# A change to a kernel

A Trainium2 kernel in raw Bass. Each change is traced through the code before it is run; then its result is given, and at the end why.

## The inputs

From the reference program:

~~~python
D_MODEL = 2048
BATCH = 1
SEQ = 256
DEPTH = 1
EPS = 1e-6
ROPE_THETA = 10000.0
Q_BLOCK = 128
MLA_HEADS = 8
MLA_Q_RANK = 768
MLA_KV_RANK = 512
MLA_NOPE = 128
MLA_ROPE = 64
MLA_V = 128
MLA_QK = MLA_NOPE + MLA_ROPE
DIFF_HEADS = 8
DIFF_HD = 64
DIFF_VD = 2 * DIFF_HD
PEER_HEADS = 8
PEER_NKEYS = 128
PEER_EXPERTS = PEER_NKEYS * PEER_NKEYS
PEER_QDIM = 256
PEER_HALF = PEER_QDIM // 2
PEER_TOPK = 16
PEER_CHUNK = 128
OFF_CQ = 0
OFF_CKV = OFF_CQ + MLA_Q_RANK
OFF_KR = OFF_CKV + MLA_KV_RANK
OFF_DQ = OFF_KR + MLA_ROPE
OFF_DK = OFF_DQ + DIFF_HEADS * 2 * DIFF_HD
OFF_DV = OFF_DK + DIFF_HEADS * 2 * DIFF_HD
OFF_GATE = OFF_DV + DIFF_HEADS * DIFF_VD
IN_COLS = OFF_GATE + 2 * D_MODEL
DEPTH_2 = 2
RET_HEADS = 4
RET_HEAD_DIM = D_MODEL // 2 // RET_HEADS
RET_WIDTH = RET_HEADS * RET_HEAD_DIM
CONV_WIDTH = D_MODEL - RET_WIDTH
CONV_K = 3
RET_CHUNK = 128
EVEN_IN = 4 * RET_WIDTH + 4 * CONV_WIDTH
ATTN_HEAD_DIM = 64
ATTN_Q_HEADS = D_MODEL // ATTN_HEAD_DIM
WINDOW = 128
def setup_inputs(seed=0):
    out = dict(first_inputs(seed))
    for name, value in second_inputs(seed + 1).items():
        if name != "x":
            out[name + "_2"] = value
    return out
def setup_inputs(seed=0):
    import zlib
    import numpy as np
    out = dict(_drawn_inputs(seed))
    spreads = {}
    factors = {'b_gate': 4.206,
     'g_cq': 5.305,
     'g_ckv': 3.95,
     'od_norm_w_2': 8.0,
     'od_q_norm_w_2': 8.0,
     'od_k_norm_w_2': 8.0,
     'od_sinks_2': 56.242}
    for name, (base, spread) in spreads.items():
        noise = np.random.default_rng([zlib.crc32(name.encode()), seed]).standard_normal(out[name].shape)
        drawn = base * np.exp(spread * noise) if base else spread * noise
        out[name] = __import__('jax').numpy.asarray(drawn.astype(out[name].dtype))
    for name, factor in factors.items():
        out[name] = (out[name] * factor).astype(out[name].dtype)
    return out
~~~

## The kernel

This version passes the check below. Parts that the changes do not touch are left out, as marked.

~~~python
from contextlib import ExitStack
import concourse.bass as bass
from concourse import mybir
import numpy as np
P = 128
T = 256
D = 2048
F32, F32R, U32 = mybir.dt.float32, mybir.dt.float32r, mybir.dt.uint32
ALU, ACT, AX = mybir.AluOpType, mybir.ActivationFunctionType, mybir.AxisListType
EPS = 1e-6
RAW_SLOTS = 4
SPLIT_SLOTS = 2
BLOCK = 1024
# ... lines 14 to 17 left out
QR, KVR = 768, 512
# ... lines 19 to 27 left out
FIRST = {}
_n = 0
for _name, _count in STREAM:
    FIRST[_name] = _n
    _n += _count
N_BLOCKS = _n
GEMMS = {"w_narrow": (1, 8), "w_att": (8, 8), "w_gate": (8, 8), "w_uq": (3, 3), "w_ukv": (4, 2), "w_oa": (4, 4),
         "w_ob": (4, 4), "w_out": (4, 8), "w_qp": (4, 8), "w_ein": (16, 8), "w_eout": (4, 8), "w_oin": (9, 8),
         "w_oout": (4, 8)}
N_EXPERT_TILES = 128
# ... lines 38 to 41 left out
for _name, _ in STREAM:
    FIRST_CHUNK[_name] = _n
    _n += GEMMS[_name][0] if _name in GEMMS else (N_EXPERT_TILES if _name == "w_u" else 0)
class Count:
    def __init__(self):
        self.n = 0
# ... lines 48 to 54 stand in the diff
        def sem(name):
            return ctx.enter_context(nc.semaphore(name))
# ... lines 57 to 63 left out
        hall = sb("hall", 32768)
# ... lines 65 to 74 left out
        eps = sb("eps", 1)
        ss = sb("ss", 2)
        root = sb("root", 16)
        rstd = sb("rstd", 16)
# ... lines 79 to 83 left out
        def at(kb, *shape):
            n = 1
            for s in shape:
                n *= s
            o = int(kb * 256)
            v = hall[:, o:o + n]
            if len(shape) == 2:
                v = v.rearrange("p (a b) -> p a b", a=shape[0])
            if len(shape) == 3:
                v = v.rearrange("p (a b c) -> p a b c", a=shape[0], b=shape[1])
            return v
        X = at(0, 2, D)
        KV = at(0, 2, 2048)
        MERGED = at(0, 2, D)
        CQV = at(16, 2, 1344)
# ... lines 99 to 106 left out
        JUNK = at(115.5, 2048)
# ... lines 108 to 111 left out
        G1 = at(94.5, D)
        B_GATE = at(94.5, 4096)
        G_CQ, G_CKV = at(110.5, QR), at(113.5, KVR)
# ... lines 115 to 146 left out
        GALL = at(0, N_EXPERT_TILES, T)
        X3 = at(0, 2, D)
# ... lines 149 to 155 left out
        ST = [at(104 + 1.5 * k, 384) for k in range(2)]
# ... lines 157 to 162 stand in the diff
        T3 = at(52, 20, T)
# ... lines 164 to 176 left out
        bank = [ctx.enter_context(nc.psum_tensor(f"bank{b}", [P, 512], F32)) for b in range(8)]
        raw_loaded = [sem(f"raw_loaded{s}") for s in range(RAW_SLOTS)]
        hi_ready = sem("hi_ready")
        lo_ready = sem("lo_ready")
        block_used = sem("block_used")
        chunk_out = sem("chunk_out")
        turned = sem("turned")
        turn_hi = sem("turn_hi")
        turn_out = sem("turn_out")
        side = [sem(f"side{k}") for k in range(12)]
        dve_step = sem("dve_step")
        act_step = sem("act_step")
        norm_in = sem("norm_in")
        norm_root = sem("norm_root")
        tm_ready = sem("tm_ready")
        region_free = sem("region_free")
        act_in = sem("act_in")
        act_out = sem("act_out")
        x2_saved = sem("x2_saved")
        out_saved = sem("out_saved")
        att = [{n: sem(f"att{k}_{n}") for n in ("scores", "masked", "exp", "turned", "taken", "pv", "out")}
               for k in range(3)]
        score_mm = sem("score_mm")
        score_out = sem("score_out")
        onehot = sem("onehot")
        gates_staged = sem("gates_staged")
        gates_saved = [sem(f"gates_saved{g}") for g in range(2)]
        stage_free = sem("stage_free")
        gates_back = [sem(f"gates_back{g}") for g in range(2)]
        gates_used = sem("gates_used")
        gated = sem("gated")
        whi_ready = sem("whi_ready")
        wlo_ready = sem("wlo_ready")
        ret_mm = sem("ret_mm")
        sq_ready = sem("sq_ready")
        ret_s = sem("ret_s")
        ret_o = sem("ret_o")
        ret_out = sem("ret_out")
        conv_ready = sem("conv_ready")
# ... lines 216 to 221 stand in the diff
                g = FIRST[name] + b
                width = a[name].shape[2]
                if i is None:
                    if g >= RAW_SLOTS:
                        sp.wait_ge(lo_ready, g - RAW_SLOTS + 1)
                    src = a[name][b]
                else:
                    sp.wait_ge(lo_ready, i * per + (g - RAW_SLOTS + 1))
# ... lines 230 to 235 stand in the diff
                if n > head:
# ... lines 237 to 252 stand in the diff
            load(COS, a["cos64"], 1)
            load(SIN, a["sin64"], 1)
            load(CAUSAL, a["causal"], 1)
            row("g_subln", SUBLN, 1)
            row("lambda_qk", LQ, 1)
            gp.wait_ge(region_free, freed.next())
# ... lines 259 to 271 stand in the diff
                    gp.wait_ge(gates_staged, i * 2 + (g + 3))
                    gp.dma_start(gates_dram[i * 2 + g], STAGE[:, g]).then_inc(gates_saved[g], 16)
                for g in range(2):
                    gp.wait_ge(gates_saved[g], i * 16 + 16)
                    gp.sem_inc(stage_free, 1)
            gp.wait_ge(block_used, FIRST["w_v"])
            for c in range(8):
                if c >= 2:
# ... lines 280 to 295 stand in the diff
            row("k_norm", KN, 9)
            row("sinks", SINKS, 9)
# ... lines 298 to 307 stand in the diff
                        v=[KV[:, t, h * 256 + 128:h * 256 + 256] for t in range(2)],
# ... lines 309 to 332 left out
        TURNS = {
# ... lines 334 to 352 left out
            "swa": [cols(P3, k) for k in range(16)] + [cols(K3, k) for k in range(4)],
            "o3": [cols(O3, k) for k in range(16)],
        }
# ... lines 356 to 363 stand in the diff
                n = turns.next()
                if n > 2:
                    pe.wait_ge(turn_out, n - 2)
                dst = bank[4 + n % 2]
# ... lines 368 to 374 left out
            def gemm_chunk(name, c, i, body, k0=0, width=W, beside=None, slot=0):
                _, nb = GEMMS[name]
# ... lines 377 to 381 left out
                for q in range(nb):
# ... lines 383 to 398 left out
                    mm.then_inc(block_used, 1)
# ... lines 400 to 413 left out
            def attention_steps(k):
                A, s = ATT[k], att[k]
                U = A["units"]
                def scores(u):
# ... lines 418 to 420 left out
                    dst = bank[A["score_banks"][u % nb]]
# ... lines 422 to 427 left out
                def turn_probs(u):
# ... lines 429 to 432 left out
                    dst = bank[A["turn_banks"][u % nb]]
# ... lines 434 to 437 left out
                def values(u):
# ... lines 439 to 441 left out
                    pt, dst, vd, v = A["PT"][u % 2], bank[6 + u % 2], U[u]["vd"], U[u]["v"]
                    pe.matmul(dst[:, 0:vd], pt[:, 0:128], v[0], start=True, stop=True)
                    pe.matmul(dst[:, vd:2 * vd], pt[:, 128:256], v[0], start=True, stop=False)
                    pe.matmul(dst[:, vd:2 * vd], pt[:, 256:384], v[1], start=False, stop=True).then_inc(s["pv"], 1)
# ... lines 446 to 455 left out
                        values(step - 2)
# ... lines 457 to 465 stand in the diff
                    pe.wait_ge(tm_ready, ready.next())
# ... lines 467 to 470 left out
                if slot >= 25:
# ... lines 472 to 475 left out
                        turn_probs(u - 1)
# ... lines 477 to 487 stand in the diff
            def beside_ob(slot):
                if slot == 4:
                    pe.wait_ge(tm_ready, ready.next())
# ... lines 491 to 511 stand in the diff
            pe.wait_ge(side[4], SIDE_N[4])
            for g in range(8):
                if g >= 2:
                    pe.wait_ge(score_out, g - 1)
                for j in range(4):
                    t, ch = divmod(4 * g + j, 16)
# ... lines 518 to 523 stand in the diff
                pe.wait_ge(chunk_out, g - 1 if i is None else i * 2 + (g - 1))
                for q in range(2):
                    b = FIRST["w_u"] + 2 * j + q
# ... lines 527 to 537 left out
                    mm.then_inc(block_used, 1)
# ... lines 539 to 551 left out
            pe.sem_inc(pair_mm, 2)
            with pe.Fori(0, GATE_TILES // 2) as i:
                for j in range(2):
                    expert_u(ROUTE_TILES + j, i, gate_products)
# ... lines 556 to 561 stand in the diff
                for q in range(2):
                    b = FIRST["w_v"] + 2 * j + q
# ... lines 564 to 579 left out
                    mm.then_inc(block_used, 1)
            expert_v(0, None, True, False)
            expert_v(1, None, False, False)
            with pe.Fori(1, N_EXPERT_TILES // 2 - 1) as i:
                for j in range(2):
# ... lines 585 to 590 stand in the diff
            def ret_scores(h):
# ... lines 592 to 600 left out
            def ret_values(h):
# ... lines 602 to 604 left out
                s, dst = ST[h % 2], bank[6 + h % 2]
# ... lines 606 to 608 left out
                pe.matmul(dst[:, 256:512], s[:, 256:384], v[1], start=False, stop=True).then_inc(ret_o, 1)
# ... lines 610 to 623 left out
                    turn_pair(pairs("conv_g")[slot - 70])
# ... lines 625 to 632 stand in the diff
            def beside_oin(slot):
                if slot == 26:
                    pe.wait_ge(tm_ready, ready.next())
                if slot >= 26:
                    turn_pair(pairs("swa")[slot - 26])
            gemm("w_oin", tail=4, beside=beside_oin)
# ... lines 639 to 650 stand in the diff
            norms.next()
            gives = Count()
            def done(ins):
                ins.then_inc(act_step, 1)
                act.wait_ge(act_step, steps.next())
            def split(b, i=None, per=0, width=BLOCK):
                if i is None and b >= N_BLOCKS:
                    return
                s, d = b % RAW_SLOTS, b % SPLIT_SLOTS
                if i is None:
                    act.wait_ge(raw_loaded[s], 16 * (b // RAW_SLOTS + 1))
                    if b >= SPLIT_SLOTS:
                        act.wait_ge(block_used, b - SPLIT_SLOTS + 1)
                else:
                    act.wait_ge(raw_loaded[s], i * (16 * per // RAW_SLOTS) + 16 * (b // RAW_SLOTS + 1))
                    act.wait_ge(block_used, i * per + (b - SPLIT_SLOTS + 1))
                act.activation(hi[d][:, 0:width], raw[s][:, 0:width], ACT.Copy).then_inc(hi_ready, 1)
            def gemm(name, tail=0, beside=None):
                n, nb = GEMMS[name]
                width = 640 if name == "w_narrow" else BLOCK
# ... lines 671 to 680 left out
            def turn_split(name, k0=0):
                for j, pair in enumerate(pairs(name)):
                    n = turns.next()
                    act.wait_ge(turned, n)
# ... lines 685 to 696 stand in the diff
            def attention_steps(k):
                A, s = ATT[k], att[k]
                U = A["units"]
# ... lines 700 to 707 left out
                def take(u):
# ... lines 709 to 711 left out
                    src = bank[A["turn_banks"][u % len(A["turn_banks"])]]
                    act.activation(A["PT"][u % 2], src[:, 0:384], ACT.Copy).then_inc(s["taken"], 1)
# ... lines 714 to 722 left out
            at_junk = JUNK
            act.wait_ge(norm_in, 1)
# ... lines 725 to 732 stand in the diff
                    act.wait_ge(act_in, gives.next())
                    act.activation(lam[:, 2:4], lam[:, 0:2], ACT.Exp).then_inc(act_out, 1)
                if slot == 16:
                    norm(CQV[:, :, 0:QR], QR)
# ... lines 737 to 743 left out
                        exp(u)
# ... lines 745 to 751 stand in the diff
                if slot < 8:
# ... lines 753 to 756 left out
                if slot == 8:
# ... lines 758 to 781 stand in the diff
                dst = GALL[:, j] if i is None else GALL[:, bass.ds(i * 2 + j, 1)].rearrange("p a t -> p (a t)")
                act.activation(dst, bank[2 * (g % 2)][:, 0:T], ACT.Gelu_apprx_tanh).then_inc(chunk_out, 1)
            def tile_u(j, i=None):
                b = FIRST["w_u"] + 1 + 2 * j
                split(b, i, 4)
# ... lines 787 to 796 left out
            act.sem_inc(gates_staged, 2)
# ... lines 798 to 805 left out
            act.wait_ge(stage_free, T // 4 + 2)
            with act.Fori(1, (N_EXPERT_TILES - ROUTE_TILES - GATE_TILES) // 2) as i:
                for j in range(2):
# ... lines 809 to 814 stand in the diff
                        act.wait_ge(block_used, FIRST["w_v"] + 2 * (j - 1))
                    src = GALL[:, j]
                    if j == 0:
                        act.wait_ge(gated, 1)
                else:
                    act.wait_ge(block_used, i * 4 + (FIRST["w_v"] + 2 * (j - 1)))
                    src = GALL[:, bass.ds(i * 2 + j, 1)].rearrange("p a t -> p (a t)")
                act.activation(w_hi[j % 2][:, :], src, ACT.Copy).then_inc(whi_ready, 1)
# ... lines 823 to 831 left out
            with act.Fori(1, N_EXPERT_TILES // 2 - 1) as i:
                for j in range(2):
# ... lines 834 to 841 stand in the diff
                act.wait_ge(chunk_out, n + 1)
                act.activation(v, v, ACT.Silu).then_inc(act_out, 1)
            def beside_ein(slot):
                if slot == 36:
                    group_root(ss2[:, 0:8], root[:, 0:8], RD)
# ... lines 847 to 854 left out
            act.wait_ge(conv_ready, 8)
# ... lines 856 to 862 stand in the diff
            def beside_oin(slot):
                if slot < 4:
# ... lines 865 to 868 left out
                    act.activation(SQ3[:, t, c], P3[:, t, c], ACT.Square).then_inc(sq_ready, 1)
# ... lines 870 to 875 left out
            silu(P3[:, :, 4096:4608], FIRST_CHUNK["w_oin"] + 8)
# ... lines 877 to 886 stand in the diff
            gives = Count()
            def done(ins):
                ins.then_inc(dve_step, 1)
                dve.wait_ge(dve_step, steps.next())
            def split(b, i=None, per=0, width=BLOCK):
                if i is None and b >= N_BLOCKS:
                    return
                s, d = b % RAW_SLOTS, b % SPLIT_SLOTS
                if i is None:
                    dve.wait_ge(hi_ready, b + 1)
                else:
                    dve.wait_ge(hi_ready, i * per + (b + 1))
                dve.tensor_tensor(lo[d][:, 0:width], raw[s][:, 0:width], hi[d][:, 0:width].bitcast(F32), ALU.subtract)\
                   .then_inc(lo_ready, 1)
            def gemm(name, take, head=0, tail=0, beside=None):
                n, nb = GEMMS[name]
                width = 640 if name == "w_narrow" else BLOCK
                loops = (n - head - tail) // 2 if n >= 8 else 0
                def chunk(c, i):
# ... lines 906 to 911 left out
                    if i is None:
                        dve.wait_ge(block_used, b + nb - 1)
                    else:
                        dve.wait_ge(block_used, i * (2 * nb) + (b + nb - 1))
# ... lines 916 to 943 left out
            def turn_plain(name, dst, first=0):
                for j in range(first, len(pairs(name))):
                    turn_take(name, dst, j)
# ... lines 947 to 961 stand in the diff
                dve.tensor_tensor(rot[:, :, 0:h], src[:, :, h:d], sin[:, 0:h].unsqueeze(1).to_broadcast([P, n, h]),
                                  ALU.mult)
                done(dve.tensor_tensor(rot[:, :, h:d], src[:, :, 0:h],
                                       sin[:, h:d].unsqueeze(1).to_broadcast([P, n, h]), ALU.mult))
# ... lines 966 to 971 left out
            def attention_steps(k):
                A, s = ATT[k], att[k]
                U = A["units"]
# ... lines 975 to 982 left out
                    dve.scalar_tensor_tensor(out=S[:, 0:128], in0=acc[:, 0:128], scalar=A["scale"],
                                             in1=A["mask"][:, 0:128], op0=ALU.mult, op1=ALU.add)
                    done(dve.scalar_tensor_tensor(out=S[:, 129:385], in0=acc[:, 128:384], scalar=A["scale"],
                                                  in1=A["mask"][:, 128:384], op0=ALU.mult, op1=ALU.add))
# ... lines 987 to 1007 left out
            def attention(k):
                mask, take = attention_steps(k)
                n = len(ATT[k]["units"])
                for step in range(n + 2):
                    if step < n:
                        mask(step)
                    if step >= 2:
# ... lines 1015 to 1032 stand in the diff
            def beside_gate(slot):
                if slot == 0:
                    dve.wait_ge(side[1], SIDE_N[1])
# ... lines 1036 to 1051 left out
                if slot == 12:
                    ready()
                    lq = LQ.rearrange("p (a d) -> p a d", a=4)
                    for j in range(2):
                        ins = dve.tensor_tensor(JUNK[:, j * 64:j * 64 + 64], lq[:, 2 * j], lq[:, 2 * j + 1], ALU.mult)
                    done(ins)
# ... lines 1058 to 1071 stand in the diff
                    turn_take("diff", TT_D, slot - 17)
# ... lines 1073 to 1081 left out
            dve.wait_ge(att[1]["out"], 2 * H)
# ... lines 1083 to 1090 stand in the diff
                    if slot % 2 == 0:
                        done(dve.tensor_tensor(SQ_D[:, t], O_D[:, t], O_D[:, t], ALU.mult))
                    else:
                        done(dve.tensor_reduce(ss2[:, 8 * t:8 * t + 8], heads(SQ_D[:, t], 8), AX.X, ALU.add))
                if slot == 4:
                    dve.sem_inc(norm_in, 1)
            def beside_ukv(slot):
                if slot == 1:
                    dve.wait_ge(norm_root, roots.next())
                    done(dve.reciprocal(rstd[:, 0:16], root[:, 0:16]))
                if 1 <= slot < 5:
# ... lines 1102 to 1105 left out
                    else:
                        done(dve.scalar_tensor_tensor(out=o, in0=o, scalar=1.0 - LAMBDA_INIT,
                                                      in1=SUBLN.unsqueeze(1).to_broadcast([P, 8, 128]),
                                                      op0=ALU.mult, op1=ALU.mult))
# ... lines 1110 to 1115 stand in the diff
            def beside_ob(slot):
                if slot == 0:
                    for t in range(2):
                        rope(heads(CQV[:, t, 768:832], 1),
# ... lines 1120 to 1127 left out
                if 5 <= slot < 16:
                    turn_take("mla", TT, slot - 5)
            def take_b(c, i, t, acc):
# ... lines 1131 to 1137 stand in the diff
            def take_a(c, i, t, acc):
                s = span(c, i)
                g = GATES[:, t, s]
                done(dve.tensor_tensor(g, acc[:, :], g, ALU.mult))
# ... lines 1142 to 1147 stand in the diff
            gemm("w_out", lambda c, i, t, acc: dve.tensor_tensor(X2[:, t, span(c, i)], acc[:, :], X2[:, t, span(c, i)],
                                                                  ALU.add))
# ... lines 1150 to 1162 stand in the diff
                        ins = dve.max(val[:, k, 0:8], v[:, k])
# ... lines 1164 to 1215 left out
            route = routing()
# ... lines 1217 to 1221 left out
            dve.sem_inc(act_in, 1)
# ... lines 1223 to 1229 left out
            for n_, dst in enumerate((row_t, gate_t)):
# ... lines 1231 to 1234 left out
                dve.tensor_copy(dst[:, :], bank[4 + n % 2][:, 0:T]).then_inc(turn_out, 1)
# ... lines 1236 to 1251 left out
            dve.wait_ge(chunk_out, FIRST_CHUNK["w_u"] + N_EXPERT_TILES)
            for c in range(8):
                dve.wait_ge(gates_back[c % 2], 16 * (c // 2 + 1))
                for g in range(8):
                    v = GALL[:, :, 32 * c + 4 * g:32 * c + 4 * g + 4]
                    ins = dve.tensor_tensor(v, v, GATES_BACK[c % 2][:, g].rearrange("p (t j) -> p j t", t=4), ALU.mult)
# ... lines 1258 to 1263 stand in the diff
                    src = GALL[:, j]
                else:
                    dve.wait_ge(whi_ready, i * 2 + (j + 1))
                    src = GALL[:, bass.ds(i * 2 + j, 1)].rearrange("p a t -> p (a t)")
# ... lines 1268 to 1278 left out
            with dve.Fori(1, N_EXPERT_TILES // 2 - 1) as i:
                for j in range(2):
# ... lines 1281 to 1297 stand in the diff
            turn_split("h3")
# ... lines 1299 to 1305 left out
            def beside_ein(slot):
                if slot == 0:
                    dve.wait_ge(chunk_out, FIRST_CHUNK["w_ein"] + 6)
                    dve.wait_ge(side[6], SIDE_N[6])
# ... lines 1310 to 1331 left out
                if 24 <= slot < 32 and slot % 2 == 0:
# ... lines 1333 to 1336 left out
                    dve.scalar_tensor_tensor(out=ST[h % 2], in0=bank[4 + h % 2][:, 0:384], scalar=float(RD) ** -0.5,
                                             in1=DECAY[:, h], op0=ALU.mult, op1=ALU.mult).then_inc(ret_s, 1)
# ... lines 1339 to 1343 left out
                if slot == 35:
                    done(dve.tensor_reduce(ss2[:, 0:8], sq2, AX.X, ALU.add))
                    dve.sem_inc(norm_in, 1)
                if slot == 37:
                    dve.wait_ge(norm_root, roots.next())
# ... lines 1349 to 1384 left out
                if 71 <= slot < 75:
# ... lines 1386 to 1393 left out
                    dve.sem_inc(turn_out, 1)
# ... lines 1395 to 1406 left out
            done(dve.tensor_tensor(xt_lo_t[:, 8 * T:16 * T], T2[:, 8:16].rearrange("p a b -> p (a b)"),
# ... lines 1408 to 1420 stand in the diff
            turn_split("h4")
            QK3 = [P3[:, t, 0:2304].rearrange("p (n d) -> p n d", n=36) for t in range(2)]
            def beside_oin(slot):
                if 2 <= slot < 6:
# ... lines 1425 to 1430 left out
                    if slot == 5:
                        dve.sem_inc(norm_in, 1)
                if slot == 7:
                    dve.wait_ge(side[9], SIDE_N[9])
                    dve.wait_ge(norm_root, roots.next())
# ... lines 1436 to 1471 left out
                if slot >= 27:
                    turn_take("swa", T3, slot - 27)
# ... lines 1474 to 1479 stand in the diff
            ready()
            turn_split("o3")
# ... lines 1482 to 1487 stand in the diff
    return np.ascontiguousarray(v).reshape(-1, P, 2 * width)
def _chunks(blocks, order):
    return np.ascontiguousarray(blocks.reshape(len(order), -1, P, BLOCK)[order]).reshape(-1, P, BLOCK)
# ... lines 1491 to 1537 left out
def kernel(**inputs):
# ... lines 1539 to 1545 left out
    gates = nc.dram_tensor("gates_scratch", [T // 4, P, 512], F32).ap()
# ... lines 1547 to 1549 left out
~~~

## The check

Each version is built for the chip and then run in the instruction-level simulator with its race detector on. The run must end, and the outputs must be finite and agree with the reference within bounds. A version can fail by a data race, a semaphore race, a deadlock, NaN or inf, wrong values, a read of memory that it has not written, or a refusal by the build. The simulator fills memory that was never written with NaN and refuses most reads of bytes that still belong to an earlier tile.

## Change 1, to the kernel above

~~~diff
--- before.py
+++ after.py
@@ -48,7 +48,7 @@
     def next(self, k=1):
         self.n += k
         return self.n
-def build(nc, a, out, x2_dram, gates_dram):
+def build(nc, a, out, x2_dram, gates_dram, stop=None, dbg=None):
     with ExitStack() as ctx:
         def sb(name, cols, dt=F32):
             return ctx.enter_context(nc.sbuf_tensor(name, [P, cols], dt))
@@ -157,6 +157,7 @@
         O2 = at(107, 2, 1024)
         SCR2 = at(115, 2048)
         GAIN2 = at(115, 2048)
+        G_FINAL = at(16, 2048)
         ZT = at(16, 8, T + 2)
         CONVW = at(123, 3, 8)
         P3 = at(16, 2, 4608)
@@ -216,6 +217,17 @@
         conv_hi = sem("conv_hi")
         pair_mm = sem("pair_mm")
         block = ctx.enter_context(nc.Block())
+        order = ["start", "qkv", "gates", "lat", "uqkv", "ydiff", "mla", "ymla", "xout", "qp", "route",
+                 "gall", "u", "v", "norm3", "ein", "ret", "eout", "oin", "swa", "oout"]
+        cut_at = order.index(stop) if stop else 99
+        def cut(name):
+            return order.index(name) > cut_at
+        last_block = N_BLOCKS
+        if stop:
+            ends = {"start": 0, "qkv": 72, "gates": 136, "lat": 136, "uqkv": 153, "ydiff": 169, "mla": 169,
+                    "ymla": 185, "xout": 217, "qp": 249, "route": 249, "gall": 249, "u": 505, "v": 761, "norm3": 761,
+                    "ein": 889, "ret": 889, "eout": 921, "oin": 993, "swa": 993, "oout": 1025}
+            last_block = ends[stop]
         @block.sync
         def _(sp):
             def load(name, b, i, per):
@@ -230,6 +242,9 @@
                     src = a[name][i * per + b]
                 sp.dma_start(raw[g % RAW_SLOTS][:, 0:width], src).then_inc(raw_loaded[g % RAW_SLOTS], 16)
             for name, n in STREAM:
+                if FIRST[name] >= last_block:
+                    load(name, 0, None, 0)
+                    break
                 head = n if n < 16 else n % RAW_SLOTS
                 for b in range(head):
                     load(name, b, None, 0)
@@ -237,16 +252,24 @@
                     with sp.Fori(0, (n - head) // RAW_SLOTS) as i:
                         for s in range(RAW_SLOTS):
                             load(name, head + s, i, RAW_SLOTS)
-        @block.gpsimd
-        def _(gp):
+        issued = {}
+        dbg0 = sem("dbg0")
+        dbg1 = sem("dbg1")
+        def gpsimd_main(gp):
             def load(dst, src, k):
                 gp.dma_start(dst, src).then_inc(side[k], 16)
+                issued[k] = issued.get(k, 0) + 16
             def row(name, dst, k, lo_=0, n=None):
                 v = a[name]
                 n = v.shape[1] if n is None else n
                 gp.dma_start(dst, v[:, lo_:lo_ + n].to_broadcast([P, n])).then_inc(side[k], 16)
+                issued[k] = issued.get(k, 0) + 16
             freed = Count()
-            load(X, a["x"].rearrange("(t p) d -> p t d", p=P), 0)
+            if stop:
+                gp.memset(hall[:, :], 0.0).then_inc(dbg0, 1)
+                gp.wait_ge(dbg0, 1)
+            load(X[:, 0], a["x"][0:P], 10)
+            load(X[:, 1], a["x"][P:T], 11)
             row("g_norm1", G1, 0)
             load(ident[:, :], a["ident"], 0)
             load(iota[:, :], a["iota"], 1)
@@ -259,13 +282,19 @@
             row("b_gate", B_GATE, 2)
             row("g_cq", G_CQ, 2)
             row("g_ckv", G_CKV, 2)
+            if cut("ymla"):
+                return
             gp.wait_ge(region_free, freed.next())
             load(X2, a["x"].rearrange("(t p) d -> p t d", p=P), 3)
             row("g_norm2", G2, 3)
+            if cut("xout"):
+                return
             gp.wait_ge(region_free, freed.next())
             gp.dma_start(x2_dram.rearrange("(t p) d -> p t d", p=P), X2).then_inc(x2_saved, 16)
             load(KEYS, a["keys"], 4)
             load(iota16[:, :], a["iota"][:, 0:16], 4)
+            if cut("u"):
+                return
             gp.sem_inc(stage_free, 2)
             with gp.Fori(0, GATE_TILES // 2) as i:
                 for g in range(2):
@@ -280,16 +309,19 @@
                     gp.wait_ge(gates_used, c - 1)
                 gp.dma_start(GATES_BACK[c % 2], gates_dram[8 * c:8 * c + 8].rearrange("g p n -> p g n"))\
                   .then_inc(gates_back[c % 2], 16)
+            if cut("v"):
+                return
             gp.wait_ge(x2_saved, 16)
-            gp.wait_ge(region_free, freed.next())
+            gp.wait_ge(block_used, FIRST["w_v"] + 2 * (N_EXPERT_TILES - 4))
             load(H2, x2_dram.rearrange("(t p) d -> p t d", p=P), 5)
-            row("g_final", GAIN2, 5)
+            row("g_final", G_FINAL, 5)
+            row("g_even", GAIN2, 7)
             load(COS2, a["cos256"], 6)
             load(SIN2, a["sin256"], 6)
             load(DECAY, a["decay"], 6)
             load(CONVW, a["convw"], 6)
-            gp.wait_ge(region_free, freed.next())
-            row("g_even", GAIN2, 7)
+            if cut("oin"):
+                return
             gp.wait_ge(region_free, freed.next())
             row("g_odd", GAIN3, 8)
             row("q_norm", QN, 9)
@@ -298,10 +330,12 @@
             load(COS3, a["cos64"], 9)
             load(SIN3, a["sin64"], 9)
             load(BAND, a["band"], 9)
+            if cut("oout"):
+                return
             gp.wait_ge(region_free, freed.next())
             gp.dma_start(out.rearrange("(t p) d -> p t d", p=P), X3).then_inc(out_saved, 16)
             gp.wait_ge(out_saved, 16)
-        SIDE_N = {0: 48, 1: 96, 2: 48, 3: 32, 4: 32, 5: 32, 6: 64, 7: 16, 8: 16, 9: 96}
+        SIDE_N = {10: 16, 11: 16, 0: 32, 1: 96, 2: 48, 3: 32, 4: 32, 5: 32, 6: 64, 7: 16, 8: 16, 9: 96}
         def mla_unit(h):
             r = slice(64 * (h % 2), 64 * (h % 2) + 64)
             return dict(qk=[(TT[:, h], TT[:, 12 + h]), (TT[r, 8 + h // 2], TT[r, 20])],
@@ -356,8 +390,7 @@
         def pairs(name):
             v = TURNS[name]
             return [v[k:k + 2] for k in range(0, len(v), 2)]
-        @block.tensor
-        def _(pe):
+        def tensor_main(pe):
             turns = Count()
             ready = Count()
             def turn_pair(pair):
@@ -457,9 +490,13 @@
             pe.wait_ge(side[0], SIDE_N[0])
             pe.wait_ge(tm_ready, ready.next())
             turn("h1")
+            if cut("qkv"):
+                return
             pe.wait_ge(turn_out, turns.n)
             gemm_chunk("w_narrow", 0, None, 0, width=320)
             gemm("w_att", head=2)
+            if cut("gates"):
+                return
             scores, turn_probs, values = attention_steps(1)
             def beside_gate(slot):
                 if slot == 16:
@@ -477,11 +514,17 @@
                     if odd and 0 <= u - 2 < 2 * H:
                         values(u - 2)
             gemm("w_gate", tail=8, beside=beside_gate)
+            if cut("lat"):
+                return
             pe.wait_ge(tm_ready, ready.next())
             turn("lat")
+            if cut("uqkv"):
+                return
             pe.wait_ge(turn_out, turns.n)
             gemm("w_uq")
             gemm("w_ukv", k0=6)
+            if cut("ydiff"):
+                return
             pe.wait_ge(tm_ready, ready.next())
             turn("ob")
             pe.wait_ge(turn_out, turns.n)
@@ -491,21 +534,31 @@
                 if 4 <= slot < 15:
                     turn_pair(pairs("mla")[slot - 4])
             gemm("w_ob", tail=4, beside=beside_ob)
+            if cut("mla"):
+                return
             pe.wait_ge(chunk_out, FIRST_CHUNK["w_oa"])
             pe.wait_ge(turn_out, turns.n)
             attention(0)
+            if cut("ymla"):
+                return
             pe.wait_ge(tm_ready, ready.next())
             turn("oa")
             pe.wait_ge(turn_out, turns.n)
             gemm("w_oa")
+            if cut("xout"):
+                return
             pe.wait_ge(tm_ready, ready.next())
             turn("merged")
             pe.wait_ge(turn_out, turns.n)
             gemm("w_out")
+            if cut("qp"):
+                return
             pe.wait_ge(tm_ready, ready.next())
             turn("h2")
             pe.wait_ge(turn_out, turns.n)
             gemm("w_qp")
+            if cut("route"):
+                return
             pe.wait_ge(tm_ready, ready.next())
             turn("qp")
             pe.wait_ge(turn_out, turns.n)
@@ -518,6 +571,8 @@
                     mm = pe.matmul(bank[g % 2][:, j * P:j * P + P], QPT[:, ch, t * P:t * P + P], KEYS[:, ch % 2],
                                    start=True, stop=True)
                 mm.then_inc(score_mm, 1)
+            if cut("u"):
+                return
             pe.wait_ge(score_out, 8)
             def expert_u(j, i, gates=None):
                 g = FIRST_CHUNK["w_u"] + j
@@ -556,6 +611,8 @@
             with pe.Fori(0, (N_EXPERT_TILES - ROUTE_TILES - GATE_TILES) // 2) as i:
                 for j in range(2):
                     expert_u(ROUTE_TILES + GATE_TILES + j, i)
+            if cut("v"):
+                return
             pe.wait_ge(chunk_out, FIRST_CHUNK["w_u"] + N_EXPERT_TILES)
             pe.wait_ge(gates_staged, T // 4 + 2)
             def expert_v(j, i, first, last):
@@ -585,6 +642,8 @@
                     expert_v(j, i, False, False)
             expert_v(N_EXPERT_TILES - 2, None, False, False)
             expert_v(N_EXPERT_TILES - 1, None, False, True)
+            if cut("ein"):
+                return
             pe.wait_ge(tm_ready, ready.next())
             turn("h3")
             pe.wait_ge(turn_out, turns.n)
@@ -625,8 +684,12 @@
             gemm("w_ein", tail=10, beside=beside_ein)
             pe.wait_ge(tm_ready, ready.next())
             turn("even")
+            if cut("eout"):
+                return
             pe.wait_ge(tm_ready, ready.next())
             gemm("w_eout")
+            if cut("oin"):
+                return
             pe.wait_ge(tm_ready, ready.next())
             turn("h4")
             pe.wait_ge(turn_out, turns.n)
@@ -639,12 +702,13 @@
             turn("swa", first=6)
             pe.wait_ge(turn_out, turns.n)
             attention(2)
+            if cut("oout"):
+                return
             pe.wait_ge(tm_ready, ready.next())
             turn("o3")
             pe.wait_ge(turn_out, turns.n)
             gemm("w_oout")
-        @block.scalar
-        def _(act):
+        def scalar_main(act):
             steps = Count()
             turns = Count()
             norms = Count()
@@ -685,12 +749,11 @@
                     dst = xt_hi_t[:, (k0 + 2 * j) * T:(k0 + 2 * j + len(pair)) * T]
                     act.activation(dst, bank[4 + n % 2][:, 0:len(pair) * T], ACT.Copy).then_inc(turn_hi, 1)
             def norm(src, n):
-                act.wait_ge(norm_in, norms.next())
                 for t in range(2):
-                    ins = act.activation(at_junk[:, 0:n], src[:, t], ACT.Square, accum_out=ss[:, t:t + 1])
-                    done(ins)
-                act.activation(root[:, 0:2], ss[:, 0:2], ACT.Sqrt, bias=eps[:, 0:1], scale=1.0 / n)\
-                   .then_inc(norm_root, 1)
+                    act.wait_ge(norm_in, norms.next())
+                    done(act.activation(at_junk[:, 0:n], src[:, t], ACT.Square, accum_out=ss[:, t:t + 1]))
+                    done(act.activation(root[:, t:t + 1], ss[:, t:t + 1], ACT.Sqrt, bias=eps[:, 0:1], scale=1.0 / n))
+                    act.sem_inc(norm_root, 1)
             def group_root(src, dst, n):
                 act.wait_ge(norm_in, norms.next())
                 act.activation(dst, src, ACT.Sqrt, bias=eps[:, 0:1], scale=1.0 / n).then_inc(norm_root, 1)
@@ -725,8 +788,12 @@
             split(0, width=640)
             norm(X, D)
             turn_split("h1")
+            if cut("qkv"):
+                return
             gemm("w_narrow")
             gemm("w_att")
+            if cut("gates"):
+                return
             exp, take = attention_steps(1)
             def beside_gate(slot):
                 if slot == 14:
@@ -745,7 +812,11 @@
             for pair in pairs("diff"):
                 turns.next()
             gemm("w_gate", tail=8, beside=beside_gate)
+            if cut("lat"):
+                return
             turn_split("lat")
+            if cut("uqkv"):
+                return
             def beside_uq(slot):
                 if slot == 0:
                     act.wait_ge(act_in, gives.next())
@@ -758,24 +829,38 @@
                     group_root(ss2[:, 0:16], root[:, 0:16], VD)
             gemm("w_uq", tail=3, beside=beside_uq)
             gemm("w_ukv")
+            if cut("ydiff"):
+                return
             turn_split("ob")
             for pair in pairs("mla"):
                 turns.next()
             gemm("w_ob")
+            if cut("mla"):
+                return
             attention(0)
+            if cut("ymla"):
+                return
             turn_split("oa")
             gemm("w_oa")
+            if cut("xout"):
+                return
             turn_split("merged")
             gemm("w_out")
             norm(X2, D)
+            if cut("qp"):
+                return
             turn_split("h2")
             gemm("w_qp")
+            if cut("route"):
+                return
             for pair in pairs("qp"):
                 turns.next()
             for g in range(8):
                 act.wait_ge(score_mm, g + 1)
                 act.activation(SCORES[:, 4 * g:4 * g + 4].rearrange("p a b -> p (a b)"), bank[g % 2][:, :], ACT.Copy)\
                    .then_inc(score_out, 1)
+            if cut("u"):
+                return
             act.wait_ge(x2_saved, 16)
             def gelu(j, i=None):
                 g = FIRST_CHUNK["w_u"] + j
@@ -809,6 +894,8 @@
                     tile_u(ROUTE_TILES + GATE_TILES + j, i)
             act.wait_ge(block_used, FIRST["w_v"])
             gelu(N_EXPERT_TILES - 1)
+            if cut("v"):
+                return
             def high_weights(j, i):
                 if i is None:
                     if j >= 2:
@@ -834,8 +921,12 @@
                     split_v(j, i)
             split_v(N_EXPERT_TILES - 2, None)
             split_v(N_EXPERT_TILES - 1, None)
+            if cut("norm3"):
+                return
             at_junk = at(104, D)
             norm(X3, D)
+            if cut("ein"):
+                return
             norm(X3, D)
             turn_split("h3")
             def silu(v, n):
@@ -856,7 +947,11 @@
             act.activation(xt_hi_t[:, 8 * T:16 * T], T2[:, 8:16].rearrange("p a b -> p (a b)"), ACT.Copy)\
                .then_inc(conv_hi, 1)
             turn_split("even")
+            if cut("eout"):
+                return
             gemm("w_eout")
+            if cut("oin"):
+                return
             at_junk = at(52, D)
             norm(X3, D)
             turn_split("h4")
@@ -877,10 +972,11 @@
             for pair in pairs("swa"):
                 turns.next()
             attention(2)
+            if cut("oout"):
+                return
             turn_split("o3")
             gemm("w_oout")
-        @block.vector
-        def _(dve):
+        def vector_main(dve):
             steps = Count()
             turns = Count()
             roots = Count()
@@ -947,15 +1043,16 @@
             n_hi = Count()
             def ready():
                 dve.sem_inc(tm_ready, 1)
-            def norm(src, dst, gain, ask=True):
+            def norm(src, dst, gain, ask=True, ask_next=False):
                 if ask:
-                    dve.sem_inc(norm_in, 1)
-                dve.wait_ge(norm_root, roots.next())
-                done(dve.reciprocal(rstd[:, 0:2], root[:, 0:2]))
+                    dve.sem_inc(norm_in, 2)
                 for t in range(2):
-                    ins = dve.scalar_tensor_tensor(out=dst[:, t], in0=src[:, t], scalar=rstd[:, t:t + 1], in1=gain,
-                                                   op0=ALU.mult, op1=ALU.mult)
-                done(ins)
+                    dve.wait_ge(norm_root, roots.next())
+                    done(dve.reciprocal(rstd[:, t:t + 1], root[:, t:t + 1]))
+                    done(dve.scalar_tensor_tensor(out=dst[:, t], in0=src[:, t], scalar=rstd[:, t:t + 1], in1=gain,
+                                                  op0=ALU.mult, op1=ALU.mult))
+                    if ask_next:
+                        dve.sem_inc(norm_in, 1)
             def rope(src, dst, n, d, cos, sin, scratch):
                 h = d // 2
                 rot = scratch[:, 0:n * d].rearrange("p (n d) -> p n d", n=n)
@@ -1015,18 +1112,25 @@
                         take(step - 2)
                 dve.wait_ge(att[k]["out"], n)
             dve.memset(eps[:, :], EPS).then_inc(norm_in, 1)
+            for t in range(2):
+                dve.wait_ge(side[10 + t], SIDE_N[10 + t])
+                dve.sem_inc(norm_in, 1)
+            split(0, width=640)
             dve.wait_ge(side[0], SIDE_N[0])
-            split(0, width=640)
-            norm(X, X, G1)
+            norm(X, X, G1, ask=False)
             ready()
             dve.sem_inc(region_free, 1)
             turn_split("h1")
+            if cut("qkv"):
+                return
             gemm("w_narrow", lambda c, i, t, acc: dve.tensor_copy(CQV[:, t, 512:832], acc[:, 0:320]))
             def take_att(c, i, t, acc):
                 if c < 2:
                     return dve.tensor_copy(CQV[:, t, 0:512] if c else CQV[:, t, 832:1344], acc[:, :])
                 return dve.tensor_copy(DD[:, t, span(c - 2, i)], acc[:, :])
             gemm("w_att", take_att, head=2)
+            if cut("gates"):
+                return
             dve.wait_ge(side[2], SIDE_N[2])
             mul = lambda v, w: dve.tensor_tensor(v, v, w, ALU.mult)
             mask, take = attention_steps(1)
@@ -1058,14 +1162,13 @@
                     done(dve.tensor_reduce(lam[:, 0:2], JUNK[:, 0:128].rearrange("p (a d) -> p a d", a=2), AX.X,
                                            ALU.add))
                     dve.sem_inc(act_in, 1)
-                    dve.sem_inc(norm_in, 1)
+                    dve.sem_inc(norm_in, 2)
                 if slot == 15:
                     dve.wait_ge(act_out, gives.next())
                     done(dve.tensor_tensor(lam[:, 0:1], lam[:, 3:4], lam[:, 2:3], ALU.subtract))
                     done(dve.tensor_scalar(lam[:, 0:1], lam[:, 0:1], -LAMBDA_INIT, None, ALU.add))
                 if slot == 19:
-                    norm(CQV[:, :, 0:QR], CQV[:, :, 0:QR], G_CQ, ask=False)
-                    dve.sem_inc(norm_in, 1)
+                    norm(CQV[:, :, 0:QR], CQV[:, :, 0:QR], G_CQ, ask=False, ask_next=True)
                 if slot == 24:
                     norm(CQV[:, :, 832:1344], CQV[:, :, 832:1344], G_CKV, ask=False)
                 if 17 <= slot < 25:
@@ -1083,8 +1186,12 @@
             dve.wait_ge(chunk_out, FIRST_CHUNK["w_uq"])
             dve.sem_inc(act_in, 1)
             gives.next()
+            if cut("lat"):
+                return
             ready()
             turn_split("lat")
+            if cut("uqkv"):
+                return
             def beside_uq(slot):
                 if slot < 4:
                     t = slot // 2
@@ -1110,6 +1217,8 @@
             gemm("w_uq", copy_to(QM), tail=3, beside=beside_uq)
             gemm("w_ukv", copy_to(KV), tail=4, beside=beside_ukv)
             dve.wait_ge(chunk_out, FIRST_CHUNK["w_ob"])
+            if cut("ydiff"):
+                return
             ready()
             turn_split("ob")
             dve.wait_ge(act_out, gives.n)
@@ -1131,7 +1240,11 @@
                 g = GATES[:, t, D + c * W:D + c * W + W]
                 return dve.tensor_tensor(g, acc[:, :], g, ALU.mult)
             gemm("w_ob", take_b, tail=4, beside=beside_ob)
+            if cut("mla"):
+                return
             attention(0)
+            if cut("ymla"):
+                return
             dve.sem_inc(region_free, 1)
             ready()
             turn_split("oa")
@@ -1142,6 +1255,8 @@
                 return dve.tensor_tensor(MERGED[:, t, s], g, GATES[:, t, D + c * W:D + c * W + W], ALU.add)
             gemm("w_oa", take_a)
             dve.wait_ge(chunk_out, FIRST_CHUNK["w_out"])
+            if cut("xout"):
+                return
             ready()
             turn_split("merged")
             dve.wait_ge(side[3], SIDE_N[3])
@@ -1150,13 +1265,19 @@
             dve.wait_ge(chunk_out, FIRST_CHUNK["w_qp"])
             dve.sem_inc(region_free, 1)
             norm(X2, HT2, G2)
+            if cut("qp"):
+                return
             ready()
             turn_split("h2")
             gemm("w_qp", copy_to(QP))
             dve.wait_ge(chunk_out, FIRST_CHUNK["w_qp"] + 4)
+            if cut("route"):
+                return
             ready()
             turn_plain("qp", QPT)
             dve.wait_ge(score_out, 8)
+            if cut("u"):
+                return
             def top16(n, v, v2, val, idx, size):
                 for first in range(0, n, 2 * size):
                     for k in range(first, first + 2 * size):
@@ -1258,6 +1379,8 @@
                 ins.then_inc(gates_used, 1)
             dve.wait_ge(gates_used, 8)
             dve.sem_inc(gated, 1)
+            if cut("v"):
+                return
             def low_weights(j, i):
                 if i is None:
                     dve.wait_ge(whi_ready, j + 1)
@@ -1281,17 +1404,19 @@
                     split_v(j, i)
             split_v(N_EXPERT_TILES - 2, None)
             split_v(N_EXPERT_TILES - 1, None)
+            if cut("norm3"):
+                return
             dve.wait_ge(block_used, FIRST["w_ein"])
-            dve.sem_inc(region_free, 1)
             dve.wait_ge(side[5], SIDE_N[5])
             for t in range(2):
                 for n in range(4):
                     s = slice(n * W, n * W + W)
                     ins = dve.tensor_tensor(X3[:, t, s], bank[4 * t + n][:, :], H2[:, t, s], ALU.add)
-            done(ins)
-            norm(X3, X3, GAIN2)
-            dve.sem_inc(region_free, 1)
-            dve.sem_inc(norm_in, 1)
+                done(ins)
+                dve.sem_inc(norm_in, 1)
+            norm(X3, X3, G_FINAL, ask=False, ask_next=True)
+            if cut("ein"):
+                return
             dve.wait_ge(side[7], SIDE_N[7])
             norm(X3, H2, GAIN2, ask=False)
             ready()
@@ -1408,13 +1533,17 @@
                                    xt_hi_t[:, 8 * T:16 * T].bitcast(F32), ALU.subtract))
             turn_split("even")
             dve.wait_ge(turn_out, turns.n)
+            if cut("eout"):
+                return
             ready()
             add_x3 = lambda c, i, t, acc: dve.tensor_tensor(X3[:, t, span(c, i)], acc[:, :], X3[:, t, span(c, i)],
                                                             ALU.add)
             dve.sem_inc(region_free, 1)
             gemm("w_eout", add_x3)
             dve.wait_ge(chunk_out, FIRST_CHUNK["w_oin"])
-            dve.sem_inc(norm_in, 1)
+            if cut("oin"):
+                return
+            dve.sem_inc(norm_in, 2)
             dve.wait_ge(side[8], SIDE_N[8])
             norm(X3, H3, GAIN3, ask=False)
             ready()
@@ -1474,6 +1603,8 @@
             gemm("w_oin", copy_to(P3), tail=4, beside=beside_oin)
             turn_plain("swa", T3, first=5)
             attention(2)
+            if cut("oout"):
+                return
             gives.next(4)
             dve.wait_ge(act_out, gives.n)
             done(dve.tensor_tensor(O3, O3, P3[:, :, 2560:4608], ALU.mult))
@@ -1482,6 +1613,34 @@
             gemm("w_oout", add_x3)
             dve.wait_ge(chunk_out, FIRST_CHUNK["w_oout"] + 4)
             dve.sem_inc(region_free, 1)
+        dbg_sem = sem("dbg_sem")
+        @block.gpsimd
+        def _(gp):
+            gpsimd_main(gp)
+            if stop:
+                for k, n in issued.items():
+                    gp.wait_ge(side[k], n)
+                gp.wait_ge(dbg_sem, 3)
+                gp.dma_start(dbg, hall[:, :]).then_inc(dbg1, 16)
+                gp.wait_ge(dbg1, 16)
+        @block.tensor
+        def _(pe):
+            tensor_main(pe)
+            if stop:
+                pe.drain()
+                pe.sem_inc(dbg_sem, 1)
+        @block.scalar
+        def _(act):
+            scalar_main(act)
+            if stop:
+                act.drain()
+                act.sem_inc(dbg_sem, 1)
+        @block.vector
+        def _(dve):
+            vector_main(dve)
+            if stop:
+                dve.drain()
+                dve.sem_inc(dbg_sem, 1)
 def _blocks(w, width=W):
     k, n = w.shape
     v = w.reshape(k // 256, 2, P, n // width, width).transpose(3, 0, 2, 1, 4)
~~~

### Trace

1. The hunks in order.
- `build` gains `stop=None, dbg=None`. `cut`, `order` and `last_block` are added; Python only.
- `G_FINAL = at(16, 2048)`, hall KB 16 to 24.
- Sync: a `break` on `last_block`.
- GpSimd: body renamed `gpsimd_main`. `X` is loaded as two DMAs on `side[10]` and `side[11]`. One `region_free` wait becomes a `block_used` wait, another goes, and `g_final` and `g_even` get separate buffers. New semaphores `dbg0`, `dbg1`, `dbg_sem`.
- `SIDE_N`: 10 and 11 are 16, 0 drops to 32.
- Tensor, scalar, vector: bodies renamed, `cut` returns added.
- `norm` on ACT and DVE works per row tile `t`: `norm_in` and `norm_root` count 2 per norm, and `ask_next` is added.
- DVE start: `norm_in` rises after each half of `X`. The X3 addition signals per `t`. Two `region_free` increments go.
- The block functions call the mains at the end.

2. The stop code. With the default, `cut_at = order.index(stop) if stop else 99`. The list has 21 names, so `cut` is always false. `FIRST[name] >= last_block` compares with `N_BLOCKS`, which no stream name reaches. `dbg` is touched only under `if stop`. `gpsimd_main` now runs after the later definitions, and the names it uses (`side`, the views) exist by then. No instruction is added by this part.

3. The halves of `X`. `side` has 12 entries, so 10 and 11 exist. `load(X[:, 0], a["x"][0:P], 10)` moves 128 rows by 2048, the same shape on both sides. `side[0]` now gets `G1` and `ident`, 32, as in `SIDE_N`. DVE waits `side[10+t]` before the matching `sem_inc`, so ACT reads `X[:, t]` only once it has landed. DVE waits `side[0]` before reading `G1`. Closed.

4. `norm_in` at the start. ACT: `norms.next()` gives 1 and `act.wait_ge(norm_in, 1)` covers `eps`. Then `norm(X, D)` waits 2 and 3. DVE: `memset(eps).then_inc(norm_in, 1)`, then two `sem_inc`, total 3.
Question: can a `sem_inc` land before the memset's own increment? Before the change, `split(0)` waited on `hi_ready`, which ACT raises only after `norm_in` is 1. Now only a DMA wait stands between them. The Trainium skill's PSUM page says a sequencer-only instruction waits for dispatch of earlier work, not completion. So nothing printed strictly ties the memset to the next increment. A `[128, 1]` memset against a 1 MiB DMA wait leaves a wide margin in time. All three increments come from one queue in program order, and with all three counted the total is exact. Whether the detector regards this pair as unordered is not shown. It stays open as a possible semaphore race.

5. Deadlock at the start. ACT passes 1 from the memset, then does `split(0)`. DVE passes the DMA waits, which need no engine other than GpSimd, then waits `hi_ready` at 1. ACT then waits norm_in 2 and 3, already due. DVE waits `norm_root`, which ACT raises. No cycle.

6. Norm counts afterwards.
- CQ: slot 12 adds 2, and ACT's norm waits 4 and 5. Slot 19 with `ask_next` adds 2 for CKV, 6 and 7.
- Group root in the `w_ukv` phase: +1 at slot 4, one wait.
- X2: `ask=True` adds 2.
- X3: one increment per `t` after `done(ins)`, two waits. `ask_next=True` gives two more for the second norm.
- `ein` slot 35: +1 against `group_root`. H3: `sem_inc(norm_in, 2)`. `oin` slot 5: +1.

Each norm takes `roots.next()` twice and ACT does `sem_inc(norm_root, 1)` twice. A group takes one of each. The counts agree.

7. Overlap within a norm. ACT's `Square` of t=1 runs beside DVE's in-place write of t=0: different halves of `X`. `root[:, t:t+1]` is rewritten for the next norm only after DVE's `done(dve.reciprocal(...))` and the later `sem_inc`. `at_junk` is written twice by ACT with `done` between. The `Sqrt` result is complete before `act.sem_inc(norm_root, 1)` because of its `done`. For X3, the second norm's `Square` of t=0 starts after `done` of the t=0 write. Closed.

8. `region_free`. Printed DVE increments that remain: after h1, after `attention(0)`, after `w_out`, before `w_eout`, at the end: 5. GpSimd waits that remain: before the side 2 rows, X2, the x2 save, `g_odd`, the output: 5. Two were removed on each side, so the numbers shift together.

9. The early loads. GpSimd waits `block_used >= FIRST["w_v"] + 2 * 124`. Each `expert_v` uses two blocks, so tiles 0 to 123 are done. `GALL[:, j]` is 256 fp32, KB j to j+1. ACT reads it into `w_hi`, DVE reads it for the low part, and the tile's products need both, so the reads precede the `block_used` count. KB 0 to 124 is free; tiles 124 to 127 (KB 124 to 128) are still live.
`G_FINAL` 16 to 24 and `GAIN2` 115 to 123 fit. `CONVW` at 123 has 24 fp32, 96 bytes, inside tile 123. The bases of `H2`, `COS2`, `SIN2` and `DECAY` are left out: any above KB 124 would race, as would an `H2` overlapping 16 to 24. No printed line puts them there.

10. `G_FINAL` and neighbours. X3 is KB 0 to 16, so its writes miss it. ACT's junk at KB 104 to 112 misses both gains. `ZT` at 16 belongs to the later convolution phase, and each norm write with `G_FINAL` closes with `done`. DVE waits `side[5]` at 32 (`H2` and `G_FINAL`) before the first norm. `side[7]` guards `GAIN2` before the second. `GAIN2` is written once with `g_even`, so the removed `region_free` wait has no earlier reader to protect. `x2_saved` still precedes the DRAM read.

11. X3 addition. `block_used >= FIRST["w_ein"]` still stands before the banks are read, so the accumulation is finished. `done(ins)` per `t` waits for the last of four additions on a FIFO engine before the signal, the same form as the former single `done`.

12. Weighing. Arithmetic, operands and counts are consistent. The riskiest new access is the early DMA into `hall` while experts 124 to 127 run, closed for the printed views by `gp.wait_ge(block_used, FIRST["w_v"] + 2 * (N_EXPERT_TILES - 4))`. What remains is first the memset increment followed by `sem_inc` on `norm_in`, a possible semaphore race, then the unseen bases. Neither is certain, so a pass is the likelier forecast.

Verdict before the run: it passes the check (chance of passing: 66 in 100).

### Result

The version failed with a semaphore race.

~~~text
SemaphoreRace: DVE (I-13523) increments semaphore 125:norm_in from 1 to 2 and is not ordered after Activation (I-10943)'s wait for it >= 1, which can be met by DVE (I-13521) (incremented it to 1) and also by this update: on hardware the wait may pass after either.
~~~

## Trying a fix

Step 4 left this pair open: I-13521 is the `eps` memset raising 125:norm_in to 1, and I-13523 is likely the first `dve.sem_inc(norm_in, 1)`, raising it to 2 against Activation's wait I-10943. The repair tried here orders that increment after the memset's completion.

~~~diff
--- before.py
+++ after.py
@@ -1113,4 +1113,5 @@
                 dve.wait_ge(att[k]["out"], n)
             dve.memset(eps[:, :], EPS).then_inc(norm_in, 1)
+            dve.wait_ge(norm_in, 1)
             for t in range(2):
                 dve.wait_ge(side[10 + t], SIDE_N[10 + t])
~~~

DVE now issues its two later increments only after the memset's increment has been seen, so the update to 2 is ordered after the only one that ACT's wait for 1 counts. The wait needs nothing but DVE's own memset, so it adds no cycle, and all counts stay as they were. The other increments of `norm_in` and `norm_root` follow a wait or one another. The remaining risk is the early load into views whose bases are left out. Chance of passing: 84 in 100.

The patched version passed the check.

The run confirms that the added wait removes the reported race and that no second fault shows in the check; the patched version was not run on a chip. It cures the fault: DVE's later increments follow the memset's own. Nothing of the change is given up, only DVE's freedom to pass the memset before it completes. Moving `split(0, width=640)` back ahead of the loop over `side[10 + t]` would also order the two increments, after ACT's first wait (not run).

## Why change 1 failed

An increment that a wait did not count is safe when it is ordered after the wait, or after the increments that the wait counted; here it was ordered after neither. The rule comes from the race message and from the way the detector judges a wait for at least a count.

In the passing kernel `split(0, width=640)` stood on DVE ahead of the next `norm_in` increment, and its wait on `hi_ready` put that increment after ACT's first wait.

A chip could in principle reach 2 from the two `sem_inc` and let the first `Sqrt` read unwritten `eps`. The memset's lead over the DMA waits makes that improbable (not run).

The trace in hindsight. Step 4 found the pair and the removed protection, then left it open: "Whether the detector regards this pair as unordered is not shown." It leaned on "a wide margin in time", which orders nothing, and on "with all three counted the total is exact", although ACT's first wait is for 1, not 3. Its ground that "All three increments come from one queue in program order" holds for their issue and not for when they land. The check lists semaphore races and runs a race detector, and the printed code has no wait between the memset and the first `sem_inc` that covers the memset or ACT's wait.

Step 12 then ranked this fault first among what remained, called it not certain, and still forecast a pass. The missing order does not depend on the schedule.

Step 6 also misplaces one increment: the group root's +1 at slot 4 stands in `beside_uq`, in the `w_uq` phase, not in `w_ukv`; only DVE's wait for the root is in `beside_ukv`. The count is unaffected. The recount supports the other counts: three startup increments against waits 1, 2 and 3; five `region_free` increments against five waits. The unseen bases that steps 9 and 12 left open are the same in the patched version, so no fault there stopped its run.

To carry over. When a change reorders increments and waits around a semaphore, check that each increment a wait does not count is ordered after that wait or after the increments it counts. A DMA wait gives neither order merely by usually taking longer than the counted instruction.
